# A change to a kernel

A Trainium2 kernel in raw Bass. Each change is traced through the code before it is run; then its result is given, and at the end why.

## The inputs

From the reference program:

~~~python
D_MODEL = 2048
BATCH = 1
SEQ = 256
DEPTH = 1
CHUNK = 64
QUERY_BLOCK = 128
SB_HEADS = 8
SB_HEAD_DIM = 128
MLA_HEADS = 8
MLA_NOPE_DIM = 128
MLA_ROPE_DIM = 64
MLA_V_DIM = 128
MLA_Q_RANK = 768
MLA_KV_RANK = 512
N_BRANCHES = 2
D_FF = -(-8 * D_MODEL // (3 * 256)) * 256
ROPE_THETA = 10000.0
NORM_EPS = 1e-6
NEG_INF = -1e30
SB_WIDTH = SB_HEADS * SB_HEAD_DIM
MLA_QK_DIM = MLA_NOPE_DIM + MLA_ROPE_DIM
IN_WIDTHS = [SB_WIDTH, SB_WIDTH, SB_WIDTH, MLA_Q_RANK, MLA_KV_RANK, MLA_ROPE_DIM, N_BRANCHES * D_MODEL]
D_IN = int(sum(IN_WIDTHS))
IN_OFFSETS = [int(o) for o in np.cumsum(IN_WIDTHS)[:-1]]
DEPTH_2 = 2
GRID_W = 64
N_MIXERS = 2
BLOCK_Q = 128
CHUNK_2 = 128
RMS_EPS = 1e-6
LN_EPS = 1e-5
A_HEADS = 16
A_KV_HEADS = 4
A_HEAD_DIM = D_MODEL // A_HEADS
A_GROUP = A_HEADS // A_KV_HEADS
A_WIDTH = A_HEADS * A_HEAD_DIM
A_KV_WIDTH = A_KV_HEADS * A_HEAD_DIM
A_IN = 2 * A_WIDTH + 2 * A_KV_WIDTH
R_HEADS = 8
R_QK_DIM = D_MODEL // R_HEADS
R_V_DIM = 2 * R_QK_DIM
def setup_inputs(seed=0):
    out = dict(first_inputs(seed))
    for name, value in second_inputs(seed + 1).items():
        if name != "x":
            out[name + "_2"] = value
    return out
def setup_inputs(seed=0):
    import zlib
    import numpy as np
    out = dict(_drawn_inputs(seed))
    spreads = {}
    factors = {'q_norm': 2.935, 'attn_q_gain_2': 8.0, 'attn_k_gain_2': 8.0}
    for name, (base, spread) in spreads.items():
        noise = np.random.default_rng([zlib.crc32(name.encode()), seed]).standard_normal(out[name].shape)
        drawn = base * np.exp(spread * noise) if base else spread * noise
        out[name] = __import__('jax').numpy.asarray(drawn.astype(out[name].dtype))
    for name, factor in factors.items():
        out[name] = (out[name] * factor).astype(out[name].dtype)
    return out
~~~

## The kernel

This version passes the check below. Parts that the changes do not touch are left out, as marked.

~~~python
from collections import namedtuple
from contextlib import ExitStack
import numpy as np
import concourse.bass as bass
from concourse import mybir
F32, F32R, I32 = mybir.dt.float32, mybir.dt.float32r, mybir.dt.int32
ALU = mybir.AluOpType
ACT = mybir.ActivationFunctionType
AX = mybir.AxisListType
ds = bass.ds
P = 128
T = 2
TOK = T * P
D = 2048
DK = D // P
# ... lines 16 to 27 left out
R = 4
UE = 1024
CW = 512
UNITS = {}
# ... lines 32 to 35 left out
    UNITS[_name] = _n
    _n += _u
N_UNITS = _n
TILES = {"ffn": 0, "a": 8, "r": 16}
BANKED = {"out": 0, "down": 7, "aout": 14, "rout": 21}
DVE_STAGE = {name: i + 1 for i, name in enumerate(('r1', 'ang', 'krot_done', 'rlat', 'mla_end', 'r2', 'attn_end', 'ret_end'))}
# ... lines 42 to 45 left out
def repeat(eng, n, body, own=None, last=False):
# ... lines 47 to 63 left out
class Own:
    def __init__(self, eng, sem):
        self.eng, self.sem = eng, sem
        self.base, self.k, self.i, self.per = 0, 0, 0, 0
    def mark(self, instruction):
        instruction.then_inc(self.sem, 1)
        self.k += 1
    def now(self):
        assert not self.per
        return self.base + self.k
# ... lines 74 to 87 left out
        self.base, self.k, self.i, self.per = self.base + n * self.per, 0, 0, 0
Apart = namedtuple("Apart", "hi lo raw landed landings order room")
# ... lines 90 to 96 stand in the diff
        top = [lo_end]
        size = nc.sbuf_usable_end - lo_end
        def place(name, shape, dt, offset):
            n = 4
            for s in shape[1:]:
                n *= s
            assert offset + n <= lo_end + size, (name, offset + n - lo_end, size)
            return nc.alloc_sbuf_tensor_at(name, shape, dt, offset=offset)
        def put(name, shape, dt):
            t = place(name, shape, dt, top[0])
            n = 4
            for s in shape[1:]:
                n *= s
            top[0] += -(-n // 32) * 32
            return t
# ... lines 112 to 114 left out
        xh = put("xh", [P, DK, TOK], F32R)
        xl = put("xl", [P, DK, TOK], F32R)
        s0 = put("s0", [P, T, CW], F32)
        s1 = put("s1", [P, T, CW], F32)
        ident = put("ident", [P, P], F32)
        ident_r = put("ident_r", [P, P], F32R)
        ntri = put("ntri", [P, P], F32R)
        nones = put("nones", [P, P], F32R)
        mask_sb = put("mask_sb", [P, 3 * P], F32R)
        mask_mla = put("mask_mla", [P, T * TOK], F32R)
# ... lines 125 to 130 stand in the diff
        rlat = put("rlat", [P, 4], F32)
        r2 = put("r2", [P, 2], F32)
        ssum = put("ssum", [P, 16], F32)
        rs_v = put("rs_v", [P, 16], F32)
        rs_y = put("rs_y", [P, 16], F32)
        rs_t = put("rs_t", [P, 16], F32)
        warm = put("warm", [P, 2], F32)
        mark = put("mark", [P, 1], F32)
# ... lines 139 to 144 left out
        mv = put("mv", [P, 2, 2], F32)
        lg = put("lg", [P, 16], F32)
        h0 = -(-top[0] // 512) * 512
        h = place("h", [P, T, D], F32, h0)
        K = 1024
# ... lines 150 to 209 left out
        apl = place("apl", [P, T, TOK], F32R, h0 + 82 * K)
        obuf = place("obuf", [P, 2, 4, TOK], F32, h0 + 95 * K)
# ... lines 212 to 218 stand in the diff
        ptl = place("ptl", [P, 2, T, TOK], F32R, h0 + 36 * K)
        rvh = place("rvh", [P, 2, T, R_V], F32R, h0 + 40 * K)
# ... lines 221 to 229 left out
        lng2 = place("lng2", [P, 2, D], F32, h0 + 32 * K)
        acc = ctx.enter_context(nc.psum_tensor("acc", [P, 2, T, CW], F32))
        aux = ctx.enter_context(nc.psum_tensor("aux", [P, 4, CW], F32))
        banks = [acc[:, 0, 0], acc[:, 0, 1], acc[:, 1, 0], acc[:, 1, 1], aux[:, 0], aux[:, 1], aux[:, 2], aux[:, 3]]
        whole = [acc[:].rearrange("p a b c -> p (a b c)"), aux[:].rearrange("p a c -> p (a c)")]
        names = {}
        def sem(name):
            if name not in names:
                names[name] = ctx.enter_context(nc.semaphore(name))
            return names[name]
        landed = [sem(f"weights_landed{s}") for s in range(R)]
        hi_done, lo_done, used = sem("hi_done"), sem("lo_done"), sem("unit_used")
        apart_hi, apart_lo = sem("apart_hi"), sem("apart_lo")
        apart = {}
        def set_apart(first, places):
            for j, (at_kb, room) in enumerate(places):
                both = place(f"apart{first + j}", [P, 2, UE], F32R, h0 + at_kb * K)
                whole_ = place(f"apart_raw{first + j}", [P, UE], F32, h0 + at_kb * K + 4 * UE)
                apart[first + j] = Apart(both[:, 0], both[:, 1], whole_[:], sem(f"apart_landed{j}"), 16 * (len(apart) // R + 1),
                                         len(apart), room)
        set_apart(UNITS["up"] - 2 * R, ((48, None), (56, None), (64, None), (72, None)))
        set_apart(UNITS["up"], ((102, None), (16, None), (24, ("out_stage", 8)), (32, ("out_stage", 16))))
        set_apart(UNITS["aqkv"] - 2 * R, ((84, None), (92, None), (100, None), (16, ("down_stage", 8))))
        set_apart(UNITS["aqkv"], ((24, ("down_stage", 16)), (32, ("down_stage", 24)), (40, ("down_stage", 32)),
# ... lines 254 to 260 stand in the diff
            return base % R, base // R + i * (per // R) - skipped // R, n - skipped, n
        def is_apart(n):
            return isinstance(n, int) and n in apart
        def used_first(n):
            return n - 2 * R + 1 if is_apart(n - R) else n - R + 1
        consts, act_own, dve_own = sem("consts"), sem("act_own"), sem("dve_own")
# ... lines 267 to 270 left out
        def _(sp):
# ... lines 272 to 330 left out
            def ret(i):
                cols = [i * CW, i * CW + 2048, i * 1024 + 4096, i * 1024 + 4608, i * 1024 + 8192, i * 1024 + 8704]
# ... lines 333 to 336 left out
            for n in range(4 * T):
                t, cols = n // 4, slice(n % 4 * CW, (n % 4 + 1) * CW)
                sp.wait_ge(sem("result"), n + 1)
                sp.dma_start(out[t * P:(t + 1) * P, cols], h[:, t, cols]).then_inc(sem("stored"), 16)
            sp.wait_ge(sem("stored"), 16 * 4 * T)
        @block.gpsimd
        def _(pool):
# ... lines 344 to 350 stand in the diff
                            (mask_raw[:, 2 * P:5 * P], c_mask_sb), (mask_raw[:, 5 * P:9 * P], c_mask_mla)])
            pool.wait_ge(sem("dve_stage"), DVE_STAGE["mla_end"])
            pool.dma_start(h[:], x.rearrange("(t p) n -> p t n", p=P)).then_inc(sem("x_again"), 16)
            bring("gains_in", [(gbc1[:], g_post_mix.partition_broadcast(P))])
            pool.wait_ge(sem("mixer_done"), 8)
            bring("gains_in", [(gbc2[:], g_post_ffn.partition_broadcast(P))])
            pool.wait_ge(sem("ffn_done"), 8)
# ... lines 358 to 365 stand in the diff
                              (dist[:, 0], c_dist_f.rearrange("(t p) n -> p t n", p=P)),
# ... lines 367 to 373 stand in the diff
                pe.matmul(dst, lh, rh, start=start, stop=False, skip_group_check=True)
                pe.matmul(dst, lh, rl, start=False, stop=False, skip_group_check=True)
                return pe.matmul(dst, ll, rh, start=False, stop=stop, skip_group_check=True)
            def unit(base, i, per, pair, kt0, restart=None, sh=xh, sl=xl, width=CW):
                slot, turn, r, n = unit_of(base, i, per)
                pe.wait_ge(lo_done, r + 1)
                for k in range(2):
                    for t in range(T):
                        tok = slice(t * P, (t + 1) * P)
# ... lines 383 to 385 left out
                last.then_inc(used, 1)
# ... lines 387 to 392 left out
            def turn_block(t, b, done, name):
                pe.wait_ge(sem(done), 4 * t + b + 1)
                for j in range(4):
                    last = pe.transpose(banks[4 * t + b][:, j * P:(j + 1) * P],
                                        h[:, t, (4 * b + j) * P:(4 * b + j + 1) * P], ident[:])
                last.then_inc(sem("tile_tr"), 1)
            def turn_after(bank, blocks, done, name):
                for b in blocks.get(bank, ()):
                    turn_block(0, b, done, name)
            def rows(name, n_kt, sh, sl, free, turned, copied, meanwhile=None):
                def by_tile():
                    for t in range(T):
                        tok = slice(t * P, (t + 1) * P)
                        for half in range(2):
# ... lines 407 to 410 left out
                            for c in range(2):
                                cols = slice(c * CW, (c + 1) * CW)
# ... lines 413 to 425 left out
                def body(i):
                    for k in range(4):
                        pe.wait_ge(sem(name + "_stage"), i * 4 + k + 3)
                        for half in range(2):
                            slot, turn, r, n = unit_of(UNITS[name] + 4 + 2 * k + half, i, 8)
                            pe.wait_ge(lo_done, r + 1)
                            for c in range(2):
                                for t in range(T):
                                    tok = slice(t * P, (t + 1) * P)
                                    cols = slice(c * CW, (c + 1) * CW)
# ... lines 436 to 439 left out
                def half_body():
                    for k in range(2):
                        kt = n_kt - 6 + k
                        pe.wait_ge(sem(name + "_stage"), kt + 1)
                        for half in range(2):
                            slot, turn, r, n = unit_of(UNITS[name] + 2 * kt + half, 0, 4)
                            pe.wait_ge(lo_done, r + 1)
                            for c in range(2):
                                for t in range(T):
                                    tok = slice(t * P, (t + 1) * P)
                                    cols = slice(c * CW, (c + 1) * CW)
# ... lines 451 to 453 left out
                def deep():
                    for t in range(T):
                        tok = slice(t * P, (t + 1) * P)
                        for half in range(2):
                            for c in range(2):
                                cols = slice(c * CW, (c + 1) * CW)
                                for kt in range(n_kt - 4, n_kt):
                                    slot, turn, r, n = unit_of(UNITS[name] + 2 * kt + half, 0, 4)
                                    hi, lo = (apart[n].hi, apart[n].lo) if is_apart(n) else (whi[:, slot], wlo[:, slot])
                                    if t == 0 and c == 0:
                                        pe.wait_ge(sem(name + "_stage"), kt + 1)
# ... lines 465 to 470 left out
                                if (t, half, c) == (1, 1, 1):
                                    last.then_inc(used, 2 * R)
# ... lines 473 to 488 left out
            def first_unit():
                for k in range(2):
                    pe.wait_ge(sem("x_split"), k + 1)
                    pe.wait_ge(lo_done if k else first_lo, 1)
                    for t in range(T):
                        tok = slice(t * P, (t + 1) * P)
                        last = three(acc[:, 1, t], xh[:, k, tok], xl[:, k, tok], whi[:, 0, k * CW:(k + 1) * CW],
                                     wlo[:, 0, k * CW:(k + 1) * CW], start=k == 0, stop=False)
                last.then_inc(used, 1)
            def qkv(i):
                for c in range(2):
                    at_least(pe, sem("qkv_evA"), i * 2 + c - 1)
# ... lines 501 to 507 stand in the diff
                        if first and c == 0 and u == 0:
# ... lines 509 to 545 left out
                        pe.wait_ge(sem("dve_stage"), DVE_STAGE["krot_done"])
# ... lines 547 to 581 left out
            for c in range(4):
# ... lines 583 to 588 left out
                for u in range(2):
                    slot, turn, r, n = unit_of(UNITS["ukv"] + 2 * c + u, 0, 4)
                    pe.wait_ge(lo_done, r + 1)
                    for k in range(2):
                        for t in range(T):
                            tok = slice(t * P, (t + 1) * P)
# ... lines 595 to 651 left out
            def mla_logits(n, hh):
# ... lines 653 to 656 left out
                for t in range(T):
                    tok, keys = slice(t * P, (t + 1) * P), slice(0, (t + 1) * P)
                    cols = slice(t * TOK, t * TOK + (t + 1) * P)
# ... lines 660 to 713 left out
            def mix_copied():
                pe.wait_ge(sem("mix_cpA"), 4)
# ... lines 716 to 726 stand in the diff
                    for u in range(4):
                        n = UNITS[phase] + u
# ... lines 729 to 736 stand in the diff
                                         start=u == 0 and k == 0, stop=False)
                        if t == 1:
                            last.then_inc(used, 1)
# ... lines 740 to 745 left out
            def up(i):
                first = isinstance(i, int) and i == 0
                at_least(pe, sem("up_act"), i)
                for u in range(4 if first else 0, 16):
                    if first and u in (4, 6):
                        pe.wait_ge(sem("tile_lo"), TILES["ffn"] + u // 2 + 5)
# ... lines 752 to 764 left out
            def a_turn(c):
# ... lines 766 to 768 left out
                turn_blocks(s1, 4).then_inc(sem("a_ctr"), 1)
# ... lines 770 to 774 left out
                        pe.wait_ge(sem("tile_lo"), TILES["a"] + u // 2 + 5)
# ... lines 776 to 778 left out
            def ag_logits(n, e, kv):
                pe.wait_ge(sem("ag_q"), n + 1)
                at_least(pe, sem("ag_exp"), n - 1)
                for t in range(T):
                    tok = slice(t * P, (t + 1) * P)
# ... lines 784 to 843 left out
            def ag_turned():
                pe.wait_ge(sem("ag_pl"), 16)
# ... lines 846 to 853 stand in the diff
                turn_blocks(s1, 4).then_inc(sem("r_ctr"), 1)
            def r_scores(n, hh):
                pe.wait_ge(sem("r_qlo"), n)
                for jt in range(T):
                    keys = slice(jt * P, (jt + 1) * P)
# ... lines 859 to 863 left out
            def r_out(i, hh):
                pe.wait_ge(sem("r_pl"), i * 2 + hh + 1)
                pe.wait_ge(sem("r_evD"), i * 6 + hh + 3)
                for t in range(T):
                    tok = slice(t * P, (t + 1) * P)
# ... lines 869 to 875 left out
            def ret(i):
                first = isinstance(i, int) and i == 0
                for c in range(6):
# ... lines 879 to 886 stand in the diff
                        if c == 1 and u == 4:
# ... lines 888 to 915 left out
        def _(act):
            own = Own(act, act_own)
            A = nc.scalar.activation
            def split(base, i, per):
                slot, turn, r, n = unit_of(base + R, i, per)
                if isinstance(n, int) and n >= N_UNITS:
                    return
                if is_apart(n):
                    act.wait_ge(apart[n].landed, apart[n].landings)
                    A(apart[n].hi, apart[n].raw, ACT.Copy).then_inc(apart_hi, 1)
                    return
                act.wait_ge(landed[slot], 16 * (turn + 1))
                at_least(act, used, used_first(n))
                A(whi[:, slot], raw[:, slot], ACT.Copy).then_inc(hi_done, 1)
            def stage(name, src, sh, kt0, i=0):
                kt = i * 4 + kt0
# ... lines 932 to 963 left out
            def x_hi(k):
                if k in pieces:
                    act.wait_ge(sem(f"x_in{pieces.index(k)}"), 16)
                A(xh[:, k], xT_raw[:, k], ACT.Copy, scale=gpre_c[:, k:k + 1]).then_inc(sem("x_hi"), 1)
# ... lines 968 to 972 left out
            for u in range(1, R):
                x_hi(2 * u)
                x_hi(2 * u + 1)
                split(u - R, 0, R)
            def x_squares():
# ... lines 978 to 984 stand in the diff
                A(dst, acc[:, pair, 0] if src is None else src, ACT.Copy, scale=scale).then_inc(sem(name), 1)
# ... lines 986 to 990 left out
            def bring_tokens(n):
                t, cols = n // 4, slice(n % 4 * CW, (n % 4 + 1) * CW)
                act.dma_start(x_tok[:, t, cols], x[t * P:(t + 1) * P, cols]).then_inc(sem("x_tok_in"), 16)
            def qkv(i):
                for c in range(2):
                    for u in range(8):
# ... lines 997 to 1007 left out
                        if c == 1 and u == 3 and first:
                            act.wait_ge(sem("dve_stage"), DVE_STAGE["r1"])
# ... lines 1010 to 1020 left out
            act.wait_ge(sem("dve_stage"), DVE_STAGE["ang"])
# ... lines 1022 to 1030 left out
            def lat_hi(blocks):
                for b in blocks:
                    act.wait_ge(sem("lat_tr"), b // 2 + 1)
                    A(latTh[:, b], aux[:, b // 2 % 4, (b % 2) * TOK:(b % 2 + 1) * TOK], ACT.Copy,
                      scale=glat_c[:, b:b + 1]).then_inc(sem("lat_hi"), 1)
# ... lines 1036 to 1055 left out
            act.wait_ge(sem("dve_stage"), DVE_STAGE["rlat"])
# ... lines 1057 to 1199 left out
            def bank_ready(name, end, b):
                if b < 7:
                    act.wait_ge(sem("bank_done"), BANKED[name] + b + 1)
                else:
                    act.wait_ge(used, end)
            def squares(name, end, b):
                bank_ready(name, end, b)
                if b >= 4:
                    act.wait_ge(sem("ss_banks"), BANKED[name] // 7 * 8 + b - 3)
                A((s0, s1)[b % 4 // 2][:, b % 2], banks[b], ACT.Square,
                  accum_out=ssum[:, b:b + 1]).then_inc(sem("ss_banks"), 1)
            def hi_of_tile(name, t, b, gain=None):
                act.wait_ge(sem("tile_tr"), TILES[name] + 4 * t + b + 1)
                src, dst = banks[4 * t + b], xh[:, 4 * b:4 * b + 4, t * P:(t + 1) * P]
                if gain is None:
                    last = A(dst, src.rearrange("p (k n) -> p k n", k=4), ACT.Copy)
                else:
# ... lines 1217 to 1236 stand in the diff
            def h_squares():
                for t in range(T):
# ... lines 1239 to 1243 left out
            def up_cp(j, bank=0):
                act.wait_ge(sem("up_tr"), j + 1)
                A(flat(actT[:, ds(j * 4, 2)]), aux[:, bank], ACT.Copy).then_inc(sem("up_cpA"), 1)
            def up(i):
                for u in range(16):
# ... lines 1249 to 1255 left out
                    if u == 7:
                        if isinstance(i, int) and i == 0:
                            act.wait_ge(sem("dve_stage"), DVE_STAGE["r2"])
                        act.wait_ge(used, i * 16 + UNITS["up"] + 8)
# ... lines 1260 to 1269 left out
            def a_ev(c, pair, done):
                act.wait_ge(used, done)
# ... lines 1272 to 1309 left out
            def ag_exp(n, e):
                act.wait_ge(sem("ag_max"), n + 1)
                at_least(act, sem("ag_ptr"), n - 1)
                for t in range(T):
                    last = A(ap_[:, e % 2, t], aux[:, e % 2, t * TOK:(t + 1) * TOK], ACT.Exp,
                             bias=nmax[:, e, t:t + 1], accum_out=psum_[:, e, t:t + 1])
# ... lines 1316 to 1320 left out
            def ag_silu(g, pair):
                act.wait_ge(used, g * 8 + UNITS["ag"] + 8)
                at_least(act, sem("ag_ctr"), g)
                A(s0[:], acc[:, pair], ACT.Silu).then_inc(sem("ag_silu"), 1)
            def ag(i):
                for c in range(2):
# ... lines 1327 to 1338 left out
                    for u in range(8):
# ... lines 1340 to 1351 left out
                        if c == 1 and u in (1, 3, 5, 6) and isinstance(i, int) and i == 1:
                            act.wait_ge(sem("ag_cpD"), 1)
                            stage("aout", agT, osh3, (1, 3, 5, 6).index(u))
                        if c == 1 and u == 6 and isinstance(i, int) and i == 1:
                            A(warm[:, 1:2], warm[:, 0:1], ACT.Silu)
            repeat(act, 2, ag, last=True)
            ag_silu(3, 1)
# ... lines 1359 to 1365 stand in the diff
                A(lg[:], lg[:], ACT.Ln, scale=-1.0, bias=1.0).then_inc(sem("act_stage"), 1)
            def r_ev(i, c):
                act.wait_ge(used, i * 48 + 8 * (c + 1) + UNITS["ret"])
                if c == 0:
                    A(s0[:, 0], acc[:, 0, 0], ACT.Copy).then_inc(sem("r_evA"), 1)
                elif c == 1:
                    at_least(act, sem("r_rot"), i * 2 + 1)
                    A(s0[:, 0], acc[:, 1, 0], ACT.Copy, scale=R_QK ** -0.5).then_inc(sem("r_evA"), 1)
# ... lines 1374 to 1391 left out
            def r_gcp(n, bank=0):
                act.wait_ge(sem("r_gtr"), n + 1)
                A(flat(rgT[:, ds(n * 4, 2)]), aux[:, bank], ACT.Copy).then_inc(sem("r_gcpA"), 1)
            def ret(i):
# ... lines 1396 to 1425 left out
        def _(dve):
            own = Own(dve, dve_own)
            V = nc.vector
            def f32(x_):
                return x_.bitcast(F32)
# ... lines 1431 to 1434 left out
            def split(base, i, per):
                slot, turn, r, n = unit_of(base + R, i, per)
                if isinstance(n, int) and n >= N_UNITS:
                    return
                if is_apart(n):
                    own_room = apart[n]
                    dve.wait_ge(apart_hi, own_room.order + 1)
                    V.tensor_tensor(own_room.lo, own_room.raw, f32(own_room.hi), ALU.subtract).then_inc(apart_lo, 1)
                    return
                dve.wait_ge(hi_done, r + 1)
                at_least(dve, used, used_first(n))
                V.tensor_tensor(wlo[:, slot], raw[:, slot], f32(whi[:, slot]), ALU.subtract).then_inc(lo_done, 1)
            def stage(name, src, sh, sl, kt0, i=0):
                kt = i * 4 + kt0
# ... lines 1449 to 1483 left out
            def rsqrt_one(c, meanwhile):
                v, y, t_, ti, vh = (x_[:, c:c + 1] for x_ in (rs_v, rs_y, rs_t, rs_i, rs_h))
                own.mark(V.tensor_scalar(ti, v.bitcast(I32), 1, None, ALU.logical_shift_right))
                own.step(V.tensor_scalar(vh, v, -0.5, None, ALU.mult))
                seeded = V.tensor_scalar(y.bitcast(I32), ti, -1.0, RSQRT_SEED, ALU.mult, ALU.add)
                for n in range(3):
                    own.mark(seeded if n == 0 else V.scalar_tensor_tensor(y, t_, 1.5, y, ALU.add, ALU.mult))
                    ready = own.now()
                    meanwhile(n)
                    dve.wait_ge(dve_own, ready)
                    own.step(V.scalar_tensor_tensor(t_, y, vh, y, ALU.mult, ALU.mult))
                own.mark(V.scalar_tensor_tensor(y, t_, 1.5, y, ALU.add, ALU.mult))
                meanwhile(3)
                own.wait()
# ... lines 1498 to 1505 left out
            V.tensor_tensor(wlo[:, 0, 0:CW], raw[:, 0, 0:CW], f32(whi[:, 0, 0:CW]), ALU.subtract).then_inc(first_lo, 1)
            x_lo(1)
            dve.wait_ge(hi_done, 1)
            V.tensor_tensor(wlo[:, 0, CW:UE], raw[:, 0, CW:UE], f32(whi[:, 0, CW:UE]), ALU.subtract).then_inc(lo_done, 1)
# ... lines 1510 to 1513 left out
            def first_norm():
# ... lines 1515 to 1517 left out
                V.tensor_copy(r1[:], rs_y[:, 0:2]).then_inc(sem("dve_stage"), 1)
                dve.wait_ge(sem("dve_stage"), DVE_STAGE["r1"])
            def ev(name, dst, src, scale, done):
                dve.wait_ge(used, done)
                V.tensor_scalar(dst, src, scale, None, ALU.mult).then_inc(sem(name), 1)
# ... lines 1523 to 1525 left out
            def qkv(i):
                for c in range(2):
# ... lines 1528 to 1539 left out
                        if c == 1 and u == 5 and first:
                            cp("qkv", flat(qkT[:, 2:4]), aux[:, 1], 0)
# ... lines 1542 to 1548 stand in the diff
            own.wait()
            own.step(V.tensor_scalar(kk[:], ang[:], float(1 / (2 * np.pi)), ROUND, ALU.mult, ALU.add))
            own.step(V.tensor_scalar(kk[:], kk[:], -ROUND, None, ALU.add))
            rest = 2 * np.pi
# ... lines 1553 to 1560 left out
            V.tensor_scalar(ang[:], ang[:], PI_F, -PI_F, ALU.min, ALU.max).then_inc(sem("dve_stage"), 1)
            dve.wait_ge(sem("act_stage"), ACT_STAGE["sines"])
            for half in range(2):
                cols = slice(half * 32, half * 32 + 32)
# ... lines 1565 to 1579 left out
            def k_rope():
# ... lines 1581 to 1584 left out
                V.tensor_copy(krot[:, :, ROPE:P], rtm2[:, :, 0:ROPE]).then_inc(sem("dve_stage"), 1)
# ... lines 1586 to 1593 left out
                V.tensor_copy(mark[:], rs_y[:, 0:1]).then_inc(sem("dve_stage"), 1)
# ... lines 1595 to 1737 left out
            V.tensor_copy(mark[:], rs_y[:, 0:1]).then_inc(sem("dve_stage"), 1)
# ... lines 1739 to 1741 left out
            def mix(i):
# ... lines 1743 to 1757 left out
                dve.wait_ge(used, i * 8 + UNITS["mix"] + 8)
# ... lines 1759 to 1764 left out
                V.tensor_tensor(s0[:], s0[:], s1[:], ALU.add).then_inc(sem("mix_dve"), 1)
# ... lines 1766 to 1771 left out
            def bank_ready(name, end, b):
                if b < 7:
                    dve.wait_ge(sem("bank_done"), BANKED[name] + b + 1)
                else:
                    dve.wait_ge(used, end)
            def lo_of_tile(name, t, b, gain=None):
                dve.wait_ge(sem("tile_hi"), TILES[name] + 4 * t + b + 1)
                src, tok = banks[4 * t + b], slice(t * P, (t + 1) * P)
                if gain is None:
                    last = V.tensor_tensor(xl[:, 4 * b:4 * b + 4, tok], src.rearrange("p (k n) -> p k n", k=4),
                                           f32(xh[:, 4 * b:4 * b + 4, tok]), ALU.subtract)
                else:
                    for k in range(4):
                        kt = 4 * b + k
# ... lines 1786 to 1791 stand in the diff
                def gained(t, b):
                    dve.wait_ge(sem("ss_banks"), n_before + 4 * t + b + 1)
                    if t == 1:
                        dve.wait_ge(sem(done), b + 1)
                    own.mark(V.tensor_tensor(cols(tmp, b), banks[4 * t + b], cols(gain_row, b), ALU.mult))
                def added(t):
# ... lines 1798 to 1800 left out
                    for b in range(4):
                        V.scalar_tensor_tensor(cols(h[:, t], b), cols(tmp, b), rs_y[:, t:t + 1], cols(h[:, t], b),
                                               ALU.mult, ALU.add).then_inc(sem(done), 1)
# ... lines 1804 to 1816 left out
            dve.wait_ge(sem("gains_in"), 16)
            add_normed(0, "ffn", "up", gbc1, tmp1, "mixer_done", gffn_c)
            def ffn_norm():
# ... lines 1820 to 1824 left out
                V.tensor_copy(mark[:], rs_y[:, 0:1]).then_inc(sem("dve_stage"), 1)
# ... lines 1826 to 1852 left out
            dve.wait_ge(sem("gains_in"), 32)
            add_normed(8, "a", "aqkv", gbc2, tmp2, "ffn_done")
            def gained_tables():
                dve.wait_ge(sem("tables_in"), 64)
                for w in range(2):
                    gain = gtab[:, w:w + 1]
# ... lines 1859 to 1991 left out
            def ag_turned():
# ... lines 1993 to 1995 left out
                V.tensor_copy(mark[:], rs_y[:, 0:1]).then_inc(sem("dve_stage"), 1)
                dve.wait_ge(sem("ag_cpD"), 4)
            rows("aout", DK, agT, osh3, osl3, ag_turned)
            def add_layer_norm(product, end, tab, done, name=None):
                def cols(x_, b):
                    return x_[:, b * CW:(b + 1) * CW]
                def added(t, b):
                    bank_ready(product, end, 4 * t + b)
                    own.mark(V.scalar_tensor_tensor(cols(h[:, t], b), cols(h[:, t], b), float(ALPHA), banks[4 * t + b],
                                                    ALU.mult, ALU.add))
                    return own.now()
                for t in range(T):
                    for b in range(4):
                        if t == 0 and name:
                            split(end - R + b, 0, R)
# ... lines 2011 to 2031 stand in the diff
                    at_least(dve, sem("r_gtr"), i * 2)
# ... lines 2033 to 2035 left out
                elif c < 4:
                    dve.wait_ge(sem("r_evA"), i * 6 + c + 1)
                    V.tensor_tensor(rvl[:, c - 2], acc[:, c % 2], f32(rvh[:, c - 2]), ALU.subtract).then_inc(sem("r_evD"), 1)
# ... lines 2039 to 2049 left out
            def r_decay_arg(n, hh):
                head = n
                own.step(V.tensor_scalar(dmat[:, hh], dist[:, 0], at2(lg, head), None, ALU.mult))
                V.scalar_tensor_tensor(dmat[:, hh], dist[:, 1], at2(lg, head + 8), dmat[:, hh], ALU.mult,
                                       ALU.add).then_inc(sem("r_dexp"), 1)
            def at2(t_, n):
                return t_[:, n:n + 1] if isinstance(n, int) else t_[:, ds(n, 1)]
            def r_qlo(n, which):
                for b in range(2):
                    dve.wait_ge(sem("r_qhi"), n * 2 + b + 1)
                    V.tensor_tensor(flat(rql[:, which, 2 * b:2 * b + 2]), aux[:, b],
                                    f32(flat(rqh[:, which, 2 * b:2 * b + 2])), ALU.subtract).then_inc(sem("r_qlo"), 1)
# ... lines 2062 to 2086 left out
            def ret(i):
# ... lines 2088 to 2125 left out
            repeat(dve, 4, ret, own, last=True)
            def r_turned():
                r_gcp(7, 3)
                V.tensor_copy(mark[:], rs_y[:, 0:1]).then_inc(sem("dve_stage"), 1)
# ... lines 2130 to 2135 stand in the diff
    f = np.float32
    j, q = np.arange(P)[:, None], np.arange(P)[None, :]
    mask_sb = np.zeros((P, 3 * P), f)
    mask_sb[:, 0:P] = np.where(j >= q, BIG, 0)
    mask_sb[:, 2 * P:] = np.where(j >= q, BIG, 0)
# ... lines 2141 to 2164 left out
def kernel(**inputs):
# ... lines 2166 to 2168 left out
    def columns(v):
        return v.reshape(-1, P).T
    arrays = {
        "x": a["x"][0], "xT": a["x"][0].T.reshape(DK, P, TOK).transpose(1, 0, 2), "positions": columns(a["positions"][0]),
        "g_pre": columns(a["norm_pre_mix"][0]), "w_in": a["w_in"][0], "b_gate": a["b_gate"][0],
        "g_lat": columns(np.concatenate([a["q_norm"][0], a["kv_norm"][0]])),
        "w_uq": a["w_uq"][0], "w_ukv": a["w_ukv"][0], "w_o_sb": a["w_o_sb"][0], "w_o_mla": a["w_o_mla"][0],
        "w_out": a["w_out"][0], "g_post_mix": a["norm_post_mix"][0], "g_ffn": columns(a["norm_pre_ffn"][0]),
        "w_gate_up": a["w_gate_up"][0], "w_down": a["w_down"][0], "g_post_ffn": a["norm_post_ffn"][0],
        "a_w_in": a["attn_w_in_2"][0], "a_q_gain": a["attn_q_gain_2"][0], "a_k_gain": a["attn_k_gain_2"][0],
# ... lines 2179 to 2184 stand in the diff
    nc = bacc.Bacc("TRN2", target_bir_lowering=False, num_devices=1)
    args = {k: nc.dram_tensor(k, v.shape, mybir.dt.from_np(v.dtype), kind="ExternalInput").ap() for k, v in arrays.items()}
    args["out"] = nc.dram_tensor("out", (TOK, D), F32, kind="ExternalOutput").ap()
# ... lines 2188 to 2190 left out
~~~

## The check

Each version is built for the chip and then run in the instruction-level simulator with its race detector on. The run must end, and the outputs must be finite and agree with the reference within bounds. A version can fail by a data race, a semaphore race, a deadlock, NaN or inf, wrong values, a read of memory that it has not written, or a refusal by the build. The simulator fills memory that was never written with NaN and refuses most reads of bytes that still belong to an earlier tile.

## Change 1, to the kernel above

~~~diff
--- before.py
+++ after.py
@@ -90,7 +90,7 @@
 def build(nc, x, xT, positions, g_pre, w_in, b_gate, g_lat, w_uq, w_ukv, w_o_sb, w_o_mla, w_out, g_post_mix,
           g_ffn, w_gate_up, w_down, g_post_ffn, a_w_in, a_q_gain, a_k_gain, a_w_out, r_w_in, r_decay, r_w_out,
           ln_gain, ln_bias, c_ident, c_ntri, c_nones, c_mask_sb, c_mask_mla, c_invf, c_cos_a, c_sin_a,
-          c_cos_r, c_sin_r, c_dist_f, c_dist_b, out):
+          c_cos_r, c_sin_r, c_dist_f, c_dist_b, ln_cols, out):
     gates_dram = nc.dram_tensor("gates_scratch", (TOK, 2 * D), F32, kind="Internal").ap()
     with ExitStack() as ctx:
         lo_end = -(-nc.sbuf_base // 512) * 512
@@ -125,6 +125,7 @@
         gpre_c = put("gpre_c", [P, DK], F32)
         gffn_c = put("gffn_c", [P, DK], F32)
         glat_c = put("glat_c", [P, 10], F32)
+        ln_c = put("ln_c", [P, 2 * DK], F32)
         cos_m = put("cos_m", [P, T, ROPE], F32)
         sin_m = put("sin_m", [P, T, ROPE], F32)
         r1 = put("r1", [P, 2], F32)
@@ -212,7 +213,7 @@
         sqt = place("sqt", [P, T, CW], F32, h0 + 88 * K)
         gtab = place("gtab", [P, 2, HD], F32, h0 + 92 * K)
         ctab = place("ctab", [P, 2, T, HD], F32, h0 + 93 * K)
-        lng1 = place("lng1", [P, 2, D], F32, h0 + 64 * K)
+        lng1 = place("lng1", [P, 2, D], F32, h0 + 48 * K)
         rqh = place("rqh", [P, 2, 4, TOK], F32R, h0 + 16 * K)
         rql = place("rql", [P, 2, 4, TOK], F32R, h0 + 24 * K)
         pth = place("pth", [P, 2, T, TOK], F32R, h0 + 32 * K)
@@ -254,7 +255,7 @@
                                      (48, ("down_stage", 40))))
         set_apart(UNITS["ret"] - 2 * R, ((16, None), (24, None), (32, None), (80, None)))
         set_apart(UNITS["ret"], ((88, None), (96, None), (40, ("aout_stage", 8)), (48, ("aout_stage", 16))))
-        set_apart(N_UNITS - 2 * R, ((24, None), (48, None), (56, None), (64, None)))
+        set_apart(N_UNITS - 2 * R, ((24, None), (48, ("residual", 8)), (56, ("residual", 8)), (64, None)))
         def unit_of(base, i, per):
             n = base + i * per
             skipped = sum(a < (n if isinstance(n, int) else base + per) for a in apart)
@@ -344,7 +345,7 @@
             def bring(name, pairs):
                 for dst, src in pairs:
                     pool.dma_start(dst, src).then_inc(sem(name), 16)
-            bring("consts", [(ident[:], c_ident), (gffn_c[:], g_ffn), (glat_c[:], g_lat),
+            bring("consts", [(ident[:], c_ident), (gffn_c[:], g_ffn), (glat_c[:], g_lat), (ln_c[:], ln_cols),
                              (pos_i[:], positions), (invf[:], c_invf.partition_broadcast(P))])
             pool.wait_ge(used, 4)
             bring("masks", [(mask_raw[:, 0:P], c_ntri), (mask_raw[:, P:2 * P], c_nones),
@@ -358,8 +359,6 @@
             bring("tables_in", [(gtab[:, 0], a_q_gain.partition_broadcast(P)), (gtab[:, 1], a_k_gain.partition_broadcast(P)),
                               (ctab[:, 0], c_cos_a.rearrange("(t p) n -> p t n", p=P)),
                               (ctab[:, 1], c_sin_a.rearrange("(t p) n -> p t n", p=P))])
-            pool.wait_ge(sem("dve_stage"), DVE_STAGE["attn_end"])
-            bring("gains_in", [(lng1[:, 0], ln_gain[0].partition_broadcast(P)), (lng1[:, 1], ln_bias[0].partition_broadcast(P))])
             pool.wait_ge(sem("attn_done"), 5)
             bring("tables_in", [(rcs[:, 0], c_cos_r.rearrange("(t p) n -> p t n", p=P)),
                               (rcs[:, 1], c_sin_r.rearrange("(t p) n -> p t n", p=P)),
@@ -367,7 +366,16 @@
                               (dist[:, 1], c_dist_b.rearrange("(t p) n -> p t n", p=P)),
                               (lg[:], r_decay.partition_broadcast(P))])
             pool.wait_ge(sem("dve_stage"), DVE_STAGE["ret_end"])
-            bring("gains_in", [(lng2[:, 0], ln_gain[1].partition_broadcast(P)), (lng2[:, 1], ln_bias[1].partition_broadcast(P))])
+            bring("gains_in", [(lng1[:, 0], ln_gain[0].partition_broadcast(P)), (lng1[:, 1], ln_bias[0].partition_broadcast(P))])
+            pool.wait_ge(sem("gains_in"), 64)
+            for n in range(8):
+                t, cols = n // 4, slice(n % 4 * CW, (n % 4 + 1) * CW)
+                pool.wait_ge(used, UNITS["rout"] + 8 + 4 * n)
+                nc.gpsimd.tensor_tensor(h[:, t, cols], h[:, t, cols], lng1[:, 0, cols], ALU.mult).then_inc(sem("regained"), 1)
+                pool.wait_ge(sem("regained"), n + 1)
+                nc.gpsimd.tensor_tensor(h[:, t, cols], h[:, t, cols], lng1[:, 1, cols], ALU.add).then_inc(sem("residual"), 1)
+                if n == 1:
+                    bring("gains_in", [(lng2[:, 0], ln_gain[1].partition_broadcast(P)), (lng2[:, 1], ln_bias[1].partition_broadcast(P))])
         @block.tensor
         def _(pe):
             def three(dst, lh, ll, rh, rl, start, stop):
@@ -501,7 +509,7 @@
                     at_least(pe, sem("qkv_evD"), i * 2 + c - 1)
                     first = isinstance(i, int) and i == 0
                     if first and c == 1:
-                        pe.wait_ge(consts, 16 * 5)
+                        pe.wait_ge(consts, 16 * 6)
                     for u in range(8):
                         if first and c == 0 and u:
                             pe.wait_ge(sem("x_split"), 2 * u + 2)
@@ -716,11 +724,9 @@
                 pe.wait_ge(sem("mix_cpD"), 4)
             rows("out", DK, osh1, osl1, lambda half: pe.wait_ge(sem(f"mix_free{half}"), 4), lambda: mix_turn(3, 2), mix_copied,
                  lambda bank: turn_after(bank, {1: (0, 1), 2: (2, 3)}, "mixer_done", "ffn"))
-            def first_units(name, phase, done, split_at=(1, 2, 5, 6), turn_late=()):
+            def first_units(name, phase, done, splits=1):
                 for t in range(T):
                     if t == 1:
-                        for b in turn_late:
-                            turn_block(0, b, done, name)
                         for b in range(4):
                             turn_block(1, b, done, name)
                     tok = slice(t * P, (t + 1) * P)
@@ -729,8 +735,8 @@
                         hi, lo = apart[n].hi, apart[n].lo
                         if t == 0:
                             pe.wait_ge(apart_lo, apart[n].order + 1)
-                        if u % 2 == 0:
-                            pe.wait_ge(sem("tile_lo"), TILES[name] + split_at[2 * t + u // 2])
+                        if u % 2 == 0 or splits == 2:
+                            pe.wait_ge(sem("tile_lo"), TILES[name] + splits * 4 * t + (splits if t + u == 0 else u * splits // 2 + 1))
                         for k in range(2):
                             last = three(acc[:, 0, t], xh[:, 2 * u + k, tok], xl[:, 2 * u + k, tok],
                                          hi[:, k * CW:(k + 1) * CW], lo[:, k * CW:(k + 1) * CW],
@@ -846,8 +852,8 @@
                 pe.wait_ge(sem("ag_o"), 16)
                 ag_turn(3, aux[:, 2:4])
             rows("aout", DK, osh3, osl3, ag_free, ag_turned, lambda: pe.wait_ge(sem("ag_cpD"), 4),
-                 lambda bank: turn_after(bank, {2: (0, 1)}, "attn_done", "r"))
-            first_units("r", "ret", "attn_done", (1, 2, 3, 4), (2, 3))
+                 lambda bank: turn_after(bank, {1: (0, 1), 2: (2, 3)}, "attn_done", "r"))
+            first_units("r", "ret", "attn_done", 2)
             def r_turn(n):
                 pe.wait_ge(sem("r_rot"), n + 1)
                 at_least(pe, sem("r_qlo"), 2 * n)
@@ -879,8 +885,8 @@
                     at_least(pe, sem("r_evA"), i * 6 + c - 1)
                     at_least(pe, sem("r_evD"), i * 6 + c - 1)
                     for u in range(4 if first and c == 0 else 0, 8):
-                        if first and c == 0 and u in (4, 6):
-                            pe.wait_ge(sem("tile_lo"), TILES["r"] + u + 2)
+                        if first and c == 0:
+                            pe.wait_ge(sem("tile_lo"), TILES["r"] + 8 + u + 1)
                         unit(UNITS["ret"] + 8 * c + u, i, 48, c % 2, 2 * u)
                         if c == 0 and u == 3 and not first:
                             r_gturn(i - 1, 1)
@@ -978,7 +984,7 @@
                 act.wait_ge(sem("x_tok_in"), 16 * 8)
                 for t in range(T):
                     own.step(A(whole[1], x_tok[:, t], ACT.Square, accum_out=ssum[:, t:t + 1]))
-                act.wait_ge(consts, 80)
+                act.wait_ge(consts, 16 * 6)
                 A(ident_r[:], ident[:], ACT.Copy).then_inc(sem("act_stage"), 1)
             def ev(name, c, pair, base, dst, scale, src=None):
                 act.wait_ge(used, base)
@@ -1217,20 +1223,36 @@
                     for k in range(4):
                         last = A(dst[:, k], src[:, k * P:(k + 1) * P], ACT.Copy, scale=gain[:, 4 * b + k:4 * b + k + 1])
                 last.then_inc(sem("tile_hi"), 1)
-            def between(product, name, phase, gain=None, normed=True):
+            def hi_folded(t, b):
+                act.wait_ge(sem("tile_tr"), TILES["r"] + 4 * t + b + 1)
+                if t:
+                    act.wait_ge(sem("tile_lo"), TILES["r"] + 2 * b + 2)
+                src, tok, whole_ = banks[4 * t + b], slice(t * P, (t + 1) * P), (s0, s1)[b // 2][:, b % 2]
+                ready = []
+                for k in range(4):
+                    if k == 3:
+                        act.wait_ge(act_own, ready[1])
+                        A(xh[:, 4 * b:4 * b + 2, tok], whole_[:, 0:2 * P].rearrange("p (k n) -> p k n", k=2),
+                          ACT.Copy).then_inc(sem("tile_hi"), 1)
+                    kt = 4 * b + k
+                    own.mark(A(whole_[:, k * P:(k + 1) * P], src[:, k * P:(k + 1) * P], ACT.Identity, scale=ln_c[:, kt:kt + 1],
+                               bias=ln_c[:, DK + kt:DK + kt + 1]))
+                    ready.append(own.now())
+                act.wait_ge(act_own, ready[3])
+                A(xh[:, 4 * b + 2:4 * b + 4, tok], whole_[:, 2 * P:4 * P].rearrange("p (k n) -> p k n", k=2),
+                  ACT.Copy).then_inc(sem("tile_hi"), 1)
+            def between(product, name, phase, gain=None):
                 for b in range(4):
                     split(UNITS[phase] - R + b, 0, R)
-                    if normed:
-                        squares(product, UNITS[phase], b)
+                    squares(product, UNITS[phase], b)
                 for b in range(4):
-                    if normed and b == 0:
+                    if b == 0:
                         squares(product, UNITS[phase], 4)
                         squares(product, UNITS[phase], 5)
-                    if normed and b == 2:
+                    if b == 2:
                         squares(product, UNITS[phase], 6)
                     hi_of_tile(name, 0, b, gain)
-                if normed:
-                    squares(product, UNITS[phase], 7)
+                squares(product, UNITS[phase], 7)
                 for b in range(4):
                     hi_of_tile(name, 1, b, gain)
             between("out", "ffn", "up", gffn_c)
@@ -1359,7 +1381,11 @@
             def ag_turned():
                 act.wait_ge(sem("ag_cpD"), 4)
             rows("aout", DK, agT, osh3, ag_turned)
-            between("aout", "r", "ret", normed=False)
+            for b in range(4):
+                split(UNITS["ret"] - R + b, 0, R)
+            for t in range(T):
+                for b in range(4):
+                    hi_folded(t, b)
             def log_decays():
                 act.wait_ge(sem("tables_in"), 144)
                 own.step(A(lg[:], lg[:], ACT.Exp, scale=-float(np.log(2.0))))
@@ -1542,7 +1568,7 @@
                     if c == 1 or not first:
                         ev("qkv_evD", s0[:, 1], acc[:, 1 - c, 1], r1[:, 1:2], i * 16 + 8 * (c + 1) + UNITS["qk"])
             repeat(dve, 2, qkv)
-            dve.wait_ge(consts, 80)
+            dve.wait_ge(consts, 16 * 6)
             own.step(V.tensor_copy(pos_f[:], pos_i[:]))
             for t in range(T):
                 own.mark(V.tensor_scalar(ang[:, t], invf[:], pos_f[:, t:t + 1], None, ALU.mult))
@@ -1786,6 +1812,13 @@
                         last = V.scalar_tensor_tensor(xl[:, kt, tok], src[:, k * P:(k + 1) * P], gain[:, kt:kt + 1],
                                                       f32(xh[:, kt, tok]), ALU.mult, ALU.subtract)
                 last.then_inc(sem("tile_lo"), 1)
+            def lo_folded(t, b):
+                tok, whole_ = slice(t * P, (t + 1) * P), (s0, s1)[b // 2][:, b % 2]
+                for j in range(2):
+                    kts = slice(4 * b + 2 * j, 4 * b + 2 * j + 2)
+                    dve.wait_ge(sem("tile_hi"), TILES["r"] + 2 * (4 * t + b) + j + 1)
+                    V.tensor_tensor(xl[:, kts, tok], whole_[:, 2 * j * P:(2 * j + 2) * P].rearrange("p (k n) -> p k n", k=2),
+                                    f32(xh[:, kts, tok]), ALU.subtract).then_inc(sem("tile_lo"), 1)
             def add_normed(n_before, name, phase, gain_row, tmp, done, gain=None):
                 def cols(x_, b):
                     return x_[:, b * CW:(b + 1) * CW]
@@ -2011,21 +2044,26 @@
                         ready = added(t, b)
                         dve.wait_ge(dve_own, ready)
                         own.mark(V.bn_stats(stats[:, t, b], cols(h[:, t], b)))
-                        if t == 1 and b < 2 and name:
-                            lo_of_tile(name, 0, b)
+                        if t == 1 and b >= 2 and name:
+                            lo_folded(0, b - 2)
                     own.wait()
                     own.step(V.bn_aggr(mv[:, t], stats[:, t].rearrange("p a b -> p (a b)")))
                     own.step(V.tensor_scalar(rs_v[:, t:t + 1], mv[:, t, 1:2], LN_EPS, None, ALU.add))
+                    if name:
+                        rsqrt_one(t, lambda b: None)
+                        for b in range(4):
+                            V.tensor_scalar(cols(h[:, t], b), cols(h[:, t], b), mv[:, t, 0:1], rs_y[:, t:t + 1],
+                                            ALU.subtract, ALU.mult).then_inc(sem(done), 1)
+                        continue
                     rsqrt_one(t, lambda b: own.mark(V.scalar_tensor_tensor(
                         cols(h[:, t], b), cols(h[:, t], b), mv[:, t, 0:1], cols(tab[:, 0], b), ALU.subtract, ALU.mult)))
                     for b in range(4):
                         V.scalar_tensor_tensor(cols(h[:, t], b), cols(h[:, t], b), rs_y[:, t:t + 1], cols(tab[:, 1], b),
                                                ALU.mult, ALU.add).then_inc(sem(done), 1)
                 if name:
-                    for t, b in ((1, 0), (1, 1), (0, 2), (1, 2), (0, 3), (1, 3)):
-                        lo_of_tile(name, t, b)
-            dve.wait_ge(sem("gains_in"), 64)
-            add_layer_norm("aout", UNITS["ret"], lng1, "attn_done", "r")
+                    for t, b in ((0, 2), (0, 3), (1, 0), (1, 1), (1, 2), (1, 3)):
+                        lo_folded(t, b)
+            add_layer_norm("aout", UNITS["ret"], None, "attn_done", "r")
             def r_ev(i, c):
                 dve.wait_ge(used, i * 48 + 8 * (c + 1) + UNITS["ret"])
                 if c == 0:
@@ -2130,6 +2168,7 @@
                 dve.wait_ge(sem("r_gcpA"), 8)
                 dve.wait_ge(sem("r_gcpD"), 8)
             rows("rout", 32, rgT, osh4, osl4, r_turned)
+            dve.wait_ge(sem("residual"), 8)
             dve.wait_ge(sem("gains_in"), 96)
             add_layer_norm("rout", N_UNITS, lng2, "result")
 def constants():
@@ -2179,6 +2218,7 @@
         "a_w_out": a["attn_w_out_2"][0], "r_w_in": a["ret_w_in_2"][0],
         "r_decay": a["ret_decay_exp_2"][0].reshape(-1), "r_w_out": a["ret_w_out_2"][0],
         "ln_gain": a["ln_gain_2"], "ln_bias": a["ln_bias_2"],
+        "ln_cols": columns(np.concatenate([a["ln_gain_2"][0], a["ln_bias_2"][0]])),
     }
     arrays.update(constants())
     arrays = {k: np.ascontiguousarray(v) for k, v in arrays.items()}
~~~

### Trace

**Step 1. The hunks.**
- `build` takes `ln_cols`. `ln_c` is `[P, 32]` F32, 128 bytes, placed below `h0`.
- `lng1` moves from `h0+64K` to `h0+48K` (2·2048·4 = 16 KiB, so 48..64K).
- Apart places of units `N_UNITS-8..-5`: 48 and 56 gain the room `("residual", 8)`.
- Pool: `consts` has six DMAs, the `attn_end` wait and early `lng1` load go, `lng1` is loaded after `ret_end`, eight mult/add pairs update `h`, and `lng2` is loaded after n = 1.
- PE: `consts` 96, new `splits` waits on `tile_lo`, `turn_after` blocks at banks 1 and 2, `ret` waits per unit.
- ACT: `consts` 96, `hi_folded` through `s0`/`s1`, `between` without `normed`.
- DVE: `consts` 96, `lo_folded`, a normalisation without gain, wait on `residual` 8.
- Host: `ln_cols`.

**Step 2. Constants.** DMAs into `consts`: ident, gffn, glat, ln, pos, invf, six, so 96. The PE, ACT and DVE waits shown all say `16 * 6`. ACT reads `ln_c` long after its wait in `x_squares`. `columns(concat(gain, bias))` gives 4096/128 = 32 columns, gain in 0..15 and bias in 16..31. `hi_folded` uses `ln_c[:, kt]` and `ln_c[:, DK + kt]`, which agrees. `h0` grows by at most 512 bytes; the total cannot be formed from the printed lines.

**Step 3. Arithmetic.** DVE leaves `(h - mean) * rs_y` in `h`. Both pointer scalars are fp32. `own.wait()` at the end of `rsqrt_one` covers `rs_y`, and the `own.step` calls cover `mv`. ACT applies gain and bias per partition after the transpose, where a partition is a column of the model. The skill's ScalarE page gives `func(scale * in + bias)` with pointer operands, so the form is legal. `tab=None` is never touched, because `continue` comes before the lambda.

**Step 4. Counts for "r".** `TILES["r"]` is 16, and earlier phases gave 8 each. `tile_tr` runs 17..24. `tile_hi` gets two per (t, b), 17..32. `lo_folded(0,0)` waits for 17 and 18, `lo_folded(1,3)` for 16+14+1 = 31 and 32. DVE order is (0,0), (0,1) inside t = 1, then (0,2), (0,3), (1,0)..(1,3), the same as ACT's order. `tile_lo` is therefore 24 after tile 0 and 32 at the end.

**Step 5. PE waits.** For ffn and a, `splits=1`: t=0 gives 1 at u=0 and 2 at u=2; t=1 gives 5 and 6, the old tuple. For r: t=0 gives 2,2,3,4; t=1 gives 9,10,11,12. Unit u covers kt 2u and 2u+1, which is increment u+1 of the tile. In `ret`, u = 4..7 wait for 13..16. At t=0 these units need tile 0 increments 5..8, earlier in the same sequence.

**Step 6. Can the PE overwrite a bank ACT still reads?** `first_units` t=0 writes bank 0. Increment 2 of `tile_lo` follows the second `tile_hi` of (0,0), which follows all four reads of bank 0. That is why u=0 waits for 2 instead of 1. t=1 writes bank 1, and t=0, u=3 has already waited for 4, the end of (0,1). Pair 1, banks 2 and 3, is written in c=1 after `tile_lo` 32. `turn_block(1, b)` writes banks 4..7 after `attn_done` 5+b, issued after `added` has read them all. No bank conflict appears.

**Step 7. Reuse of `s0`/`s1`.** Does tile 1 overwrite what DVE still needs of tile 0? ACT waits `tile_lo` ≥ 16+2b+2, both halves of (0,b). At b=3 this is 24, reached before DVE needs any `tile_hi` of tile 1. Before tile 0, the attention gate's readers lie behind PE's turn (`ag_cpD`), and ACT waits for `tile_tr` afterwards. Later, `r_ev` writes `s0[:, 0]` after `used` ≥ `ret`+8, and PE's u=7 waited for all 32 `tile_lo`. Within ACT, k=0,1 are covered by `ready[1]` and k=2,3 by `ready[3]`. `own.now()` is outside any repeat, and one engine's in-order increments meet these waits.

**Step 8. Deadlock between PE, ACT and DVE.** `turn_after` waits only for `attn_done` 1..4, which needs tile 0's product banks and the four splits. ACT issues those splits before `hi_folded`. The placement at banks 1 and 2 is the one printed for "out"; the body that calls it with a bank number is left out. At t=1, b=2, DVE has seen `bank_done` for bank 6, and at b=3 `used` has reached the end, so blocks 0 and 1 can be turned. PE's t=0 units need only (0,0) and (0,1), both inside DVE's loop. No cycle is found.

**Step 9. `lng1` and its neighbours.** `gains_in` stands at 32, then 64 after `lng1`; Pool waits for 64 before its use and before `lng2` can raise the value. DVE waits for 96. Who else owns 48..64K at `ret_end`? Lines 221 to 229 are left out, so retention buffers there are unseen. `ret_end` follows `r_gcp(7, 3)`, hence the last PE transpose. The old places 48 and 56 had no staging room, unlike places over a staged product, which suggests `rgT` is elsewhere. `lng2` at 32..48K meets no apart place of the last set.

**Step 10. Pool on `h`.** Both operands lie in SBUF, legal for GpSimd. The skill's GPSIMD page says consecutive Pool instructions are no barrier between cores; here `regained` n+1 is waited for anyway, on the same partitions. The last `attn_done` writes precede PE's transposes of tile 1, and PE's `used` ≥ `rout`+8 follows those reads, so both write and read are ordered before Pool. n=7 waits for `rout`+36, below the `rout` total of 64 units. DVE's first read of `h` afterwards waits for `residual` 8.

**Step 11. Does the room block PE?** SP holds the load of unit `rout`+57 until `residual` 8, which needs `used` `rout`+36. Ordinary units before it are gated by `used` values near `rout`+52, already above 36. SP's loop is left out, but in unit order no cycle forms. The load over `lng1` follows all eight adds and therefore every read. DVE's final `residual` wait stands after `rows`, so its splits are not held back.

**Step 12. Removed waits.** The `attn_end` wait guarded the old `lng1` place. The table load keeps `attn_done` 5, which follows all of tile 1's product reads and hence the end of aout. The dropped DVE wait on `gains_in` 64 has no remaining reader at that point.

**Step 13. Weighing.** No fault is found in the printed lines. The riskiest new access is Pool's `lng1` load at 48..64K, released by `DVE_STAGE["ret_end"]` and closed against the later weights by `("residual", 8)`. The unseen layout and the SP loop leave some doubt. The forecast is a pass.

Verdict before the run: it passes the check (chance of passing: 82 in 100).

### Result

The version passed the check. It also gave the right result on a Trainium2 chip.

## Why change 1 passed

A near version failed with a data race:

~~~text
PsumBankConflict: PSUM bank conflict (core 0): PE WRITE(acc) and the earlier Activation READ(acc) both use PSUM bank 0, partitions 0-31, and nothing orders them: the earlier instruction is Activation instruction #1100 and engine PE is only synchronized with Activation instructions through #1099.
Prior Instruction I-12562 : ACT Activation out=[dt.float32@s0_54_set+384:[[1024, 128], [1, 128]]] in=[dt.float32@acc_set+384:[[2048, 128], [1, 128]], dt.float32@ln_c_65_set+19:[[32, 128], [1, 1]], dt.float32@ln_c_65_set+3:[[32, 128], [1, 1]], 0] func=ActivationFunctionType.Identity  update:S[act_own]++1
[cut]
~~~

From that version to this one:

~~~diff
--- before.py
+++ after.py
@@ -737,5 +737,5 @@
                             pe.wait_ge(apart_lo, apart[n].order + 1)
                         if u % 2 == 0 or splits == 2:
-                            pe.wait_ge(sem("tile_lo"), TILES[name] + splits * 4 * t + u * splits // 2 + 1)
+                            pe.wait_ge(sem("tile_lo"), TILES[name] + splits * 4 * t + (splits if t + u == 0 else u * splits // 2 + 1))
                         for k in range(2):
                             last = three(acc[:, 0, t], xh[:, 2 * u + k, tok], xl[:, 2 * u + k, tok],
~~~

The tightest place is `acc` bank 0. `hi_folded(0, 0)` reads it in four Identity calls while the PE waits to overwrite it with the first `ret` product. ACT releases the first `tile_hi` (17) after `ready[1]`, before the k = 3 Identity is issued. DVE's first `tile_lo` (17) therefore does not prove that the k = 3 read is complete. The second `tile_hi` (18) follows `act.wait_ge(act_own, ready[3])`, so `tile_lo` 18 proves that all four reads are complete. The term `(splits if t + u == 0 else ...)` makes the first wait 16 + 2 = 18.

The near version computes 16 + 0 + 0 + 1 = 17 there. Its message names PE WRITE(acc) against an Activation Identity reading `acc_set+384` in bank 0, with `ln_c` offsets 3 and 19. That is k = 3 of block (0, 0): 3 · 128 = 384, gain column 3, bias column 16 + 3. The PE was synchronized only through #1099, and the read was #1100.

The deciding rule is in the message: two engines on one bank and partition range must be ordered. The PSUM skill page says the same per bank and quadrant. The old code had one `tile_lo` per block and one `tile_hi` after the whole block, so any wait covered every read. Bank 1 is safe too: by `t == 0`, `u == 3` the PE has waited for 16 + 4 = 20.

The trace in hindsight. The forecast was right. Step 6 decided it: it asked whether the PE could overwrite a bank ACT still reads, and tied the wait of 2 to all four bank 0 reads, which the near version's message confirms. Steps 4 and 5 recount correctly (17..32; 2, 2, 3, 4, then 9..12). Step 9 rested on a guess about `rgT` in left-out lines, step 11 on the SP loop, and step 8 partly on the left-out caller of the bank callback. The simulator pass and the right result on the chip settle those doubts for this kernel: the `lng1` place and the `residual` room did not race or hang in these runs.

To carry over. When one completion signal per block is split into several, check each wait that also protected the block's source bank: the first part may prove its data ready while later reads of the same PSUM bank are still outstanding.
